# A change to a kernel

A Trainium2 kernel in raw Bass. Each change is traced through the code before it is run; then its result is given, and at the end why.

## The inputs

From the reference program:

~~~python
D_MODEL = 2048
BATCH = 1
SEQ = 256
DEPTH = 2
N_MEM = 256
W_MEM = D_MODEL // 4
W_CONV = (D_MODEL - W_MEM) // 2
W_DIFF = D_MODEL - W_MEM - W_CONV
W_MIX = W_CONV + W_DIFF + W_MEM
CONV_GROUP_DIM = 128
CONV_GROUPS = W_CONV // CONV_GROUP_DIM
CONV_WIDTH = 3
DIFF_V_DIM = 128
DIFF_HALF_DIM = 64
DIFF_HEADS = W_DIFF // DIFF_V_DIM
MEM_HEAD_DIM = 128
MEM_HEADS = W_MEM // MEM_HEAD_DIM
Q_BLOCK = 128
EPS = 1e-6
SPLIT_SIZES = (W_CONV, W_CONV, W_CONV, W_CONV,
               W_DIFF, W_DIFF, W_DIFF, W_DIFF,
               W_MEM, W_MEM)
IN_COLS = sum(SPLIT_SIZES)
DEPTH_2 = 1
HEAD_DIM_A = 64
HQ_A = 16
HKV_A = 4
GQA_GROUP = HQ_A // HKV_A
WINDOW = 128
ROPE_THETA = 10000.0
H_B = 4
DK_B = D_MODEL // 2 // H_B
DV_B = D_MODEL // H_B
GK_RANK = 16
GK_NORMALIZER = 16.0
CHUNK = 64
D_FF = ((8 * D_MODEL // 3 + 255) // 256) * 256
Q_A = HQ_A * HEAD_DIM_A
KV_A = HKV_A * HEAD_DIM_A
QK_B = H_B * DK_B
V_B = H_B * DV_B
IN_COLS_2 = sum(SPLIT_SIZES_2)
def setup_inputs(seed=0):
    out = dict(first_inputs(seed))
    for name, value in second_inputs(seed + 1).items():
        if name != "x":
            out[name + "_2"] = value
    return out
def setup_inputs(seed=0):
    import zlib
    import numpy as np
    out = dict(_drawn_inputs(seed))
    spreads = {}
    factors = {'conv_b': 5.091,
     'diff_q_norm_g': 6.739,
     'diff_k_norm_g': 6.667,
     'lambda_q1': 4.217,
     'lambda_q2': 2.691,
     'lambda_k2': 3.854,
     'diff_head_norm_g': 7.338,
     'mem_norm_g': 8.0,
     'mem_q_norm_g': 8.0,
     'mem_k_norm_g': 8.0,
     'mix_norm_pre_2': 6.053,
     'mix_norm_post_2': 44.014,
     'attn_sinks_2': 64.0,
     'b_gk_2': 5.108,
     'gla_norm_2': 42.31,
     'ffn_norm_pre_2': 36.432,
     'ffn_norm_post_2': 53.999,
     'conv_b_2': 36.984}
    for name, (base, spread) in spreads.items():
        noise = np.random.default_rng([zlib.crc32(name.encode()), seed]).standard_normal(out[name].shape)
        drawn = base * np.exp(spread * noise) if base else spread * noise
        out[name] = jnp.asarray(drawn.astype(out[name].dtype))
    for name, factor in factors.items():
        out[name] = (out[name] * factor).astype(out[name].dtype)
    return out
~~~

## The kernel

This version passes the check below. Parts that the changes do not touch are left out, as marked.

~~~python
from contextlib import ExitStack
import numpy as np
import concourse.bass as bass
from concourse import mybir
F32, F32R, I32 = mybir.dt.float32, mybir.dt.float32r, mybir.dt.int32
ALU, ACT = mybir.AluOpType, mybir.ActivationFunctionType
AX_X = mybir.AxisListType.X
P = 128
T = 256
D = 2048
KT = D // P
EPS = 1e-6
DEPTH = 2
CONV_T, DIFF_T, MEM_T = 6, 6, 4
# ... lines 15 to 17 left out
RING = 4
# ... lines 19 to 30 left out
PARAM_ROWS = {}
# ... lines 32 to 45 left out
A_X, A_B, A_C, A_G, D_Q, D_K, D_V, D_G, M_Q, M_G = 0, 6, 12, 18, 24, 30, 36, 42, 48, 52
MEM_KV = 48
O_A, K_A, V_A = 0, 40, 42
Q_B, K_B = 8, 10
# ... lines 50 to 52 left out
DIFF_SCALE, MEM_SCALE, WIN_SCALE, GLA_SCALE = 64 ** -0.5, 128 ** -0.5, 64 ** -0.5, 1.0 / 16
WINDOW, CHUNK, WIN_HEADS = 128, 64, 16
GLA_HEADS, GLA_DV_T, GLA_DK_T, GK_RANK, GK_DIV = 4, 4, 2, 16, 16.0
# ... lines 56 to 59 left out
def looped(i):
    return not isinstance(i, int)
class Stage:
    def __init__(self, name, source, per_pair, pairs, body, inputs, kind, dst, tiles=2, mod=None,
                 stride=2, beside=None, first=0, layer=0, rstd=None, norm=None):
        self.name, self.source, self.per_pair, self.pairs = name, source, per_pair, pairs
        self.body, self.inputs, self.kind, self.dst = body, inputs, kind, dst
        self.tiles, self.mod, self.stride = tiles, mod, stride
        self.beside, self.first, self.layer = beside, first, layer
# ... lines 69 to 73 left out
        self.then, self.inside = None, 0
# ... lines 75 to 77 left out
        self.unit0, self.pair0 = unit0, pair0
# ... lines 79 to 91 left out
    def __init__(self, layer=0, unit=0, parity=0):
        self.layer, self.unit, self.parity = layer, unit, parity
def make_plan(d):
# ... lines 95 to 151 left out
    for stage in s:
        unit, pair = stage.place(unit, pair)
    by_name = {stage.name: stage for stage in s}
    for name, then, inside in (("mem0", "mem1", 4), ("mem1", "x0", 4), ("out0", "x1", 3),
# ... lines 156 to 161 stand in the diff
    plan.stages, plan.s, plan.mem_in, plan.x_in, plan.y_in = s, by_name, mem_in, x_in, y_in
    plan.h2, plan.oa_in, plan.ob_in, plan.m_in, plan.f_in = h2, oa_in, ob_in, m_in, f_in
    return plan
def end_unit(stage):
    return stage.unit0 + stage.pairs * stage.per_pair
# ... lines 167 to 188 left out
def stage_turns(engine, stage, body, chain=None, links=0):
# ... lines 190 to 242 left out
    for stage in k.stages:
# ... lines 244 to 269 left out
def pe_stage(pe, k, stage):
    operand = k.AH if stage.inputs is None else k.XH
    def turn(i, last):
        for b in range(stage.body):
            bank0 = 2 * ((stage.pair0 + b) % 2)
            wait_from_zero(pe, k.evacuated, i * stage.body + (stage.pair0 + b - 1))
            for q in range(stage.per_pair):
# ... lines 277 to 280 left out
                if stage.inputs is None and b == 0:
                    pe.wait_ge(k.evacuated, stage.pair0 - UK * (stage.per_pair - q - 1))
                pe.wait_ge(k.split_ready, i * stage.units + (stage.unit0 + w + 1))
                for kc in range(UK):
                    for h in range(stage.tiles):
# ... lines 286 to 293 left out
                        mm = pe.matmul(bank[:, 0:T], k.WL[:, w % RING, kc, cols], x[:, 0:T],
                                       start=False, stop=tile == tiles - 1)
                mm.then_inc(k.unit_done, 1)
                if stage.mod is not None and w == min(MOD_AT, stage.units - 1):
                    m = i + stage.mod
                    pe.wait_ge(k.mod_step, MOD_STEPS * m + MOD_STEPS)
                    wait_from_zero(pe, k.mod_done, m)
                    for s in range(2):
                        mm = pe.matmul(k.OU[:, 1, 510 + s:511 + s],
                                       k.MODSUM[:, s * P:s * P + P], k.ONES[:, 0:1],
# ... lines 304 to 309 stand in the diff
                    chunk_sums(pe, k, stage.norm, (i * stage.body + b) // 2 - 1)
                if stage.sums_last is not None and w == 1 and not looped(i) and i == 0:
                    chunk_sums(pe, k, stage.sums_last, 3)
    stage_turns(pe, stage, turn)
    if stage.norm is not None and stage.norm != 2:
        chunk_sums(pe, k, stage.norm, 3)
# ... lines 316 to 337 left out
def act_stage(act, k, stage, chain):
    def gate(i, b, q):
        f = i * stage.body + (stage.dst + b)
        bank = 2 * ((stage.pair0 + b) % 2)
        if q == 1:
            act.wait_ge(k.unit_done, i * stage.units + (stage.unit0 + b * stage.per_pair + 2))
            act.wait_ge(k.evacuated, i * stage.body + (stage.pair0 + b))
            act.activation(k.HIGH[:, 0, :], k.ACC[:, bank, T:2 * T],
                           ACT.Copy).then_inc(k.gate_high, 1)
        elif q == 3:
            act.wait_ge(k.gate_conv, f + 1)
            act.activation(k.SG[:, :], k.CV[:, 0, :], ACT.Silu).then_inc(k.silu_ready, 1)
    def turn(i, last):
        for b in range(stage.body):
            for q in range(stage.per_pair):
                split_ahead(act, k, stage, i, b * stage.per_pair + q, last, act_split)
                act_beside(act, k, stage, i, b * stage.per_pair + q, chain)
                if stage.kind == "ffn":
                    gate(i, b, q)
# ... lines 357 to 365 stand in the diff
            wait_from_zero(act, k.evacuated, i * stage.body + (stage.pair0 + b))
            act.wait_ge(k.unit_done, i * stage.units + (stage.unit0 + (b + 1) * stage.per_pair))
# ... lines 368 to 370 left out
    links = {"diff": 2, "mem": 1, "gla": 1}.get(stage.beside, 0)
    stage_turns(act, stage, turn, chain, links)
    if stage.then is not None:
        for c in range(stage.inside, k.preps[stage.then].chunks):
            act_input_chunk(act, k, k.preps[stage.then], c)
    if stage.norm is not None:
        act_squares(act, k, stage.norm, 3, end_pair(stage))
LINKS = {"plain": 0, "gk": 0, "to_y": 0, "ffn": 8, "times": 1, "gated_add": 2, "residual": 1,
         "add_y": 1}
def dve_stage(dve, k, stage, chain):
    def mod_sums(i):
# ... lines 382 to 384 left out
        dve.tensor_tensor(k.MODS[:, bass.ds(2 * m, 2)], k.OU[:, 1, 510:512],
                          k.PARAM[:, bass.ds(2 * m + (P * group + row), 2)],
                          ALU.add).then_inc(k.mod_done, 1)
    def evacuate(i, b):
# ... lines 389 to 391 left out
        dve.wait_ge(k.high_ready, i * stage.body + (stage.pair0 + b + 1))
        if stage.rstd is not None:
# ... lines 394 to 396 left out
            dve.tensor_tensor(dst, dst, rstd_of(k, stage.rstd).rearrange(
                "p (a t) -> p a t", a=1).broadcast_to([P, 2, T]), ALU.mult).then_inc(k.evacuated, 1)
        elif stage.kind == "plain":
            dve.tensor_tensor(at(k.PR, stage.stride * j + stage.dst, 2), low, high,
                              ALU.add).then_inc(k.evacuated, 1)
        elif stage.kind == "gk":
            dve.tensor_tensor(k.GKL[:, :], low[:, 0], high[:, 0], ALU.add).then_inc(k.evacuated, 1)
        elif stage.kind == "to_y":
            dve.tensor_tensor(at(k.Y, 2 * j, 2), low, high, ALU.add).then_inc(k.evacuated, 1)
        elif stage.kind == "ffn":
            value(i, b, j, low, high)
        else:
            chain.link(dve.tensor_tensor(k.SUM[:, :, :], low, high, ALU.add))
            if stage.kind == "times":
                dst = at(k.PR, 2 * j + G_A, 2)
                dve.tensor_tensor(dst, dst, k.SUM[:, :, :], ALU.mult).then_inc(k.evacuated, 1)
# ... lines 413 to 419 left out
            dve.tensor_tensor(dst, dst, k.SUM[:, :, :], ALU.add).then_inc(k.evacuated, 1)
    def causal_conv(s, f, low, high, done):
        u, cv = k.U[:, s, :], k.CV[:, s, :]
        taps = [P * PARAM_ROWS[f"conv_w_2_{n}"][0] for n in range(3)]
        bias = P * PARAM_ROWS["conv_b_2"][0]
# ... lines 425 to 429 left out
        chain.link(dve.scalar_tensor_tensor(out=cv, in0=u[:, 1:1 + T], scalar=column(taps[1]),
                                            in1=cv, op0=ALU.mult, op1=ALU.add))
# ... lines 432 to 439 left out
    def value(i, b, j, low, high):
# ... lines 441 to 449 left out
        dve.tensor_tensor(lo, value, hi.bitcast(F32), ALU.subtract).then_inc(k.evacuated, 1)
    def turn(i, last):
        for b in range(stage.body):
            for q in range(stage.per_pair):
                w = b * stage.per_pair + q
                if w == 0 and stage.beside in ("diff", "mem") and unit_beside(stage, i) is not None:
                    dve_squares(dve, k, stage.beside, stage.first + i, unit_beside(stage, i))
                split_ahead(dve, k, stage, i, w, last, dve_split)
                if stage.mod is not None and w == min(MOD_AT, stage.units - 1):
                    mod_sums(i)
# ... lines 460 to 470 stand in the diff
                (LINKS[stage.kind] + (stage.rstd is not None)) * stage.body +
                BESIDE_LINKS[stage.beside])
    if stage.then is not None:
        for c in range(stage.inside, k.preps[stage.then].chunks):
            dve_input_chunk(dve, k, k.preps[stage.then], c)
def squares_of(k, n, c):
    first = {1: 24, 6: 40}.get(n, SQUARES) + 4 * c
    return k.PR[:, first:first + 4, :]
# ... lines 479 to 482 left out
def chunk_sums(pe, k, n, c):
    pe.wait_ge(k.squared, 4 * n + c + 1)
    for f in range(4):
        mm = pe.matmul(sums_of(k, n), k.ONES[:, :], squares_of(k, n, c)[:, f, :],
                       start=c + f == 0, stop=c + f == 6)
    if c == 3:
        mm.then_inc(k.summed, 1)
def act_squares(act, k, n, c, pairs=None):
    if pairs is not None:
        act.wait_ge(k.evacuated, pairs)
    source = k.Y if n in (0, 4, 6) else k.X
    act.activation(squares_of(k, n, c), source[:, 4 * c:4 * c + 4, :],
                   ACT.Square).then_inc(k.squared, 1)
def act_rstd(act, k, n, chain):
    out = rstd_of(k, n)
    act.wait_ge(k.summed, n + 1)
    chain.link(act.activation(out, sums_of(k, n), ACT.Ln, scale=1.0 / D, bias=k.EPS[:, 0:1]))
    act.activation(out, out, ACT.Exp, scale=-0.5).then_inc(k.rstd_ready, 1)
# ... lines 501 to 506 left out
def act_input_chunk(act, k, prep, c):
    input_waits(act, k, prep, c)
    if prep.scaled is not None:
        act.wait_ge(k.scaled, 4 * prep.scaled + c + 1)
    if prep.gain is None:
        f = 4 * c
        for first, count in prep.chunk(c):
            last = act.activation(k.XH[:, f:f + count, 0:T], k.PR[:, first:first + count, :],
                                  ACT.Copy)
            f += count
        last.then_inc(k.hi_input, 1)
        return
    for f in range(4 * c, 4 * c + 4):
        if prep.shift is None:
            last = act.activation(k.XH[:, f, 0:T], prep.source(k)[:, f, :], ACT.Copy,
                                  scale=prep.gain(k)[:, f:f + 1])
        else:
            last = act.activation(k.XH[:, f, 0:T], k.PR[:, SCALED + f, :], ACT.Identity,
                                  bias=prep.shift(k)[:, f:f + 1])
    last.then_inc(k.hi_input, 1)
# ... lines 527 to 529 left out
        last = dve.scalar_tensor_tensor(out=k.PR[:, SCALED + f, :], in0=prep.source(k)[:, f, :],
                                        scalar=prep.gain(k)[:, f:f + 1],
                                        in1=rstd_of(k, prep.norm), op0=ALU.mult, op1=ALU.mult)
    last.then_inc(k.scaled, 1)
def dve_input_chunk(dve, k, prep, c):
    dve.wait_ge(k.hi_input, prep.first + c + 1)
    if prep.gain is None:
        f = 4 * c
        for first, count in prep.chunk(c):
            last = dve.tensor_tensor(k.XH[:, f:f + count, T:2 * T],
                                     k.PR[:, first:first + count, :],
                                     k.XH[:, f:f + count, 0:T].bitcast(F32), ALU.subtract)
            f += count
        last.then_inc(k.xh_ready, 1)
        return
    for f in range(4 * c, 4 * c + 4):
        hi = k.XH[:, f, 0:T].bitcast(F32)
        if prep.shift is None:
            last = dve.scalar_tensor_tensor(out=k.XH[:, f, T:2 * T], in0=prep.source(k)[:, f, :],
                                            scalar=prep.gain(k)[:, f:f + 1], in1=hi,
                                            op0=ALU.mult, op1=ALU.subtract)
        else:
            last = dve.scalar_tensor_tensor(out=k.XH[:, f, T:2 * T], in0=k.PR[:, SCALED + f, :],
                                            scalar=prep.shift(k)[:, f:f + 1], in1=hi,
                                            op0=ALU.add, op1=ALU.subtract)
    last.then_inc(k.xh_ready, 1)
# ... lines 556 to 570 left out
def make_preps(plan):
    def param(name, l=0):
        group, row, _ = PARAM_ROWS[name]
        first = P * group + row + KT * l
        return lambda k: k.PARAM[:, first:first + KT]
# ... lines 576 to 610 left out
    keys = k.MK[:, 4 * m.layer + 2 * m.unit + c, :] if kind == "mem" else k.KN[rows, 0, :]
    return q, keys
def pe_scores(pe, k, kind, u, m=None):
    pe.wait_ge(k.qk_ready, u + 1)
    if kind == "mem":
        pe.wait_ge(k.mk_ready, m.layer + 1)
# ... lines 617 to 620 left out
    mm.then_inc(k.scores_ready, 1)
def pe_turn_probs(pe, k, kind, u):
# ... lines 623 to 634 left out
    mm.then_inc(k.turned, 1)
def pe_values(pe, k, kind, u, m=None):
# ... lines 637 to 648 left out
    mm.then_inc(k.pv_ready, 1)
# ... lines 650 to 654 left out
def act_unit_norm(act, k, kind, u, chain):
    act.wait_ge(k.qk_summed, u + 1)
    chain.link(act.activation(k.RS[:, :, :], k.SC[:, 0, :].rearrange("p (a t) -> p a t", a=2),
                              ACT.Ln, scale=1.0 / (64 if kind == "diff" else P),
                              bias=k.EPS[:, 0:1]))
    act.activation(k.RS[:, :, :], k.RS[:, :, :], ACT.Exp, scale=-0.5).then_inc(k.qk_rstd, 1)
def act_exps(act, k, kind, u, sinks=None):
    scale = {"diff": DIFF_SCALE, "mem": MEM_SCALE, "win": WIN_SCALE}[kind]
    act.wait_ge(k.maxed, u + 1)
    for g in range(4):
        source = k.SC[:, g // 2, (g % 2) * T:(g % 2) * T + T] if kind == "mem" else k.PROB[:, g, :]
        last = act.activation(k.PROB[:, g, :], source, ACT.Exp, bias=k.NM[:, g:g + 1],
                              scale=scale, accum_out=k.SM[:, g:g + 1])
    if kind == "win":
        for c in range(2):
            last = act.activation(k.ES[:, 2 * c:2 * c + 2], k.NM[:, 2 * c:2 * c + 2], ACT.Exp,
                                  bias=k.SINKS[:, bass.ds(sinks + c, 1)])
# ... lines 672 to 677 left out
        last = act.activation(k.TURNED[:, :, :], k.SC[:, :, :], ACT.Copy)
    if kind != "mem":
        last = act.activation(k.VT[:, :], k.OU[:, 1, 0:T], ACT.Copy)
    last.then_inc(k.turns_copied, 1)
def dve_maxima(dve, k, kind, u, chain, head=None):
    scale = {"diff": DIFF_SCALE, "mem": MEM_SCALE, "win": WIN_SCALE}[kind]
# ... lines 684 to 687 left out
    else:
        for c in range(2):
            bias, by = (k.DIST, k.NEGS[:, bass.ds(head, 1)]) if kind == "diff" else (k.MASKW, 1.0)
# ... lines 691 to 694 left out
    if kind == "win":
# ... lines 696 to 698 left out
        scale = 1.0
    dve.tensor_scalar(k.NM[:, :], k.MX[:, :], -scale, None, ALU.mult).then_inc(k.maxed, 1)
def dve_probs(dve, k, kind, u, chain, layer=0):
# ... lines 702 to 730 left out
def pe_beside(pe, k, stage, i, w):
    if stage.beside == "gla":
        pe_linear_step(pe, k, stage.first + i, w)
    u, kind = unit_beside(stage, i), stage.beside
# ... lines 735 to 749 left out
    elif w == 7 and kind == "diff":
        pe.wait_ge(k.o_squared, i + (DIFF_T * stage.layer + stage.first + 1))
        pe.matmul(k.OU[:, 1, 0:T], k.ONES[:, :], k.SQ[:, 0, :], start=True,
                  stop=True).then_inc(k.o_summed, 1)
def act_beside(act, k, stage, i, w, chain):
    if stage.beside == "gla":
        act_linear_step(act, k, stage.first + i, w, chain)
    if stage.beside == "mem" and i == MEM_T // 2:
        act_mix_step(act, k, stage, w)
    u, kind = unit_beside(stage, i), stage.beside
# ... lines 760 to 763 left out
    elif w == 4 and kind == "mem" and i == 0:
        act.wait_ge(k.evacuated, stage.pair0)
        act_silu(act, k, M_G, MEM_T)
        act_silu(act, k, D_G, DIFF_T)
        act.preload_act_table_set("natural_log_exp_and_others")
    elif w == (4 if kind == "win" else 3):
# ... lines 770 to 775 stand in the diff
    elif w == 7 and kind == "diff":
        act.wait_ge(k.o_summed, i + (DIFF_T * stage.layer + stage.first + 1))
        chain.link(act.activation(k.SQ[:, 1, :], k.OU[:, 1, 0:T], ACT.Ln, scale=1.0 / P,
                                  bias=k.EPS[:, 0:1]))
        act.activation(k.SQ[:, 1, :], k.SQ[:, 1, :], ACT.Exp, scale=-0.5).then_inc(k.o_rstd, 1)
def dve_beside(dve, k, stage, i, w, chain):
    if stage.beside == "gla":
        dve_linear_step(dve, k, stage.first + i, w, chain)
    if stage.beside == "mem" and i == MEM_T // 2:
        dve_mix_step(dve, k, stage.layer, w, chain)
    u, kind, l = unit_beside(stage, i), stage.beside, stage.layer
# ... lines 787 to 794 left out
    elif w == 2 + late:
        head = 2 * (stage.first + i) if kind == "win" else i + stage.first
# ... lines 797 to 802 stand in the diff
    elif w == 7:
        dve_outputs(dve, k, kind, stage.first + i, u, l)
def pe_memory_keys(pe, k, l):
    pe.wait_ge(k.mk_squared, l + 1)
    pe.wait_ge(k.rstd_ready, 2)
    for c in range(2):
        pe.matmul(k.SC[:, c, :], k.ONES[:, :], k.MKSQ[:, 2 * c:2 * c + 2, :], start=True, stop=True)
    for h in range(MEM_T):
        for kc in range(2):
            mm = pe.transpose(k.OU[:, kc, h * P:h * P + P],
                              k.PR[:, MEM_KV + MEM_T + h, kc * P:kc * P + P], k.IDENT[:, :])
    mm.then_inc(k.mk_summed, 1)
def act_memory_keys(act, k, l, chain):
    act.wait_ge(k.mk_summed, l + 1)
    chain.link(act.activation(k.MKRS[:, :, :], k.SC[:, :, :], ACT.Ln, scale=1.0 / P,
                              bias=k.EPS[:, 0:1]))
# ... lines 819 to 828 stand in the diff
            out=k.MK[:, MEM_T * l + h, :], in0=keys[:, h, :], scalar=k.param("mem_k_norm_g", l),
            in1=k.MKRS[:, h // 2, (h % 2) * T:(h % 2) * T + T], op0=ALU.mult, op1=ALU.mult)
    last.then_inc(k.mk_ready, 1)
    dve.wait_ge(k.mk_ready, l + 1)
# ... lines 833 to 882 stand in the diff
                      tiles_of(k, A_G + UK, rest), ALU.mult).then_inc(k.branches_ready, 1)
    for c in range(1, 4):
        dve_input_chunk(dve, k, k.preps[f"y{l}"], c)
def dve_squares(dve, k, kind, n, u):
    wait_from_zero(dve, k.unit_out, u)
    if kind == "diff":
        for a, first in enumerate((D_Q, D_K)):
            last = dve.tensor_tensor(k.SQ[:, a, :], one(k.PR, n + first), one(k.PR, n + first),
                                     ALU.mult)
    else:
        q = k.PR[:, M_Q + 2 * n:M_Q + 2 * n + 2, :]
        last = dve.tensor_tensor(k.SQ[:, :, :], q, q, ALU.mult)
# ... lines 895 to 903 left out
        last = dve.tensor_copy(k.VS[:, :], one(k.PR, n + D_V))
# ... lines 905 to 913 left out
        last = dve.scalar_tensor_tensor(out=one(k.PR, n + D_Q), in0=k.OU[:, 0, 0:T],
                                        scalar=k.HEADG[:, l:l + 1], in1=k.SQ[:, 1, :],
                                        op0=ALU.mult, op1=ALU.mult)
# ... lines 917 to 927 left out
def pe_rotate(pe, k, j, parity, u):
    pe.wait_ge(k.evacuated, end_pair(k.plan.s["kv_a"]))
    pe.wait_ge(k.turns_copied, u)
    pe.matmul(k.SC[:, 0, 0:T], k.ROT[:, :], k.PR[:, O_A + j, :], start=True, stop=True)
    keys = k.PR[:, K_A + j // 4, :]
# ... lines 933 to 935 left out
def dve_rotate(dve, k, j, chain):
# ... lines 937 to 945 left out
    dve.tensor_copy(k.VS[:, :], k.PR[:, V_A + j // 4, :]).then_inc(k.qk_ready, 1)
# ... lines 947 to 951 left out
def pe_decays(pe, k):
    pe.wait_ge(k.wup_landed, 16)
    pe.wait_ge(k.evacuated, end_pair(k.plan.s["gk"]))
    for t in range(GLA_T):
        mm = pe.matmul(gates_psum(k, t), k.WUP[:, t * P:t * P + P], k.GKL[0:GK_RANK, :],
                       start=True, stop=True)
    mm.then_inc(k.decay_logits, 1)
def pe_linear_step(pe, k, h, w):
    if w == 5:
# ... lines 961 to 965 left out
        for e in range(GLA_DV_T):
            for tb in range(2):
                mm = pe.transpose(k.OU[:, tb, e * P:e * P + P],
                                  k.PR[:, V_B + 4 * h + e, tb * P:tb * P + P], k.IDENT[:, :])
        for c in range(4):
            half, block = slice(64 * (c % 2), 64 * (c % 2) + 64), c // 2
            for d in range(2):
                mm = pe.matmul(k.SC[half, 1, block * CHUNK:block * CHUNK + CHUNK],
# ... lines 974 to 976 left out
        mm.then_inc(k.gla_turned, 1)
    elif w in (8, 10, 12, 14):
        c = (w - 8) // 2
        if c == 0:
            pe.wait_ge(k.gla_copied, h + 1)
            pe.wait_ge(k.gla_masked, h + 1)
        half, block = slice(64 * (c % 2), 64 * (c % 2) + 64), c // 2
        if c:
            pe.wait_ge(k.state_ready, 3 * h + c)
        if c < 3:
            for d in range(2):
                mm = pe.matmul(k.SC[:, d, :], k.KTOK[half, block, d * P:d * P + P],
                               k.VTOK[half, block, :], start=True, stop=True)
            mm.then_inc(k.state_sum, 1)
        for e in range(GLA_DV_T):
            out = k.OU[:, e // 2, (e % 2) * T + c * CHUNK:(e % 2) * T + c * CHUNK + CHUNK]
            mm = pe.matmul(out, k.VTOK[half, block, e * P:e * P + P],
                           k.AT[half, block, :], start=True, stop=c == 0)
            for d in range(2) if c else ():
                mm = pe.matmul(out, k.STATE[:, c % 2, d, e * P:e * P + P],
                               k.QIN[:, d, c * CHUNK:c * CHUNK + CHUNK], start=False,
                               stop=d == 1)
        if c == 3:
            mm.then_inc(k.gla_out, 1)
    elif w == 15:
        pe.wait_ge(k.gla_squared, h + 1)
        for e in range(GLA_DV_T):
            mm = pe.matmul(k.SC[:, 0, 0:T], k.ONES[:, :], k.OSQ[:, e, :], start=e == 0,
                           stop=e == GLA_DV_T - 1)
        mm.then_inc(k.gla_summed, 1)
def act_decays(act, k, chain):
    act.wait_ge(k.logits_biased, 1)
    chain.link(act.activation(k.GTMP[:, :, :], k.DECAY[:, :, :], ACT.Abs))
    chain.link(act.activation(k.GTMP[:, :, :], k.GTMP[:, :, :], ACT.Exp, scale=-1.0))
    act.activation(k.GTMP[:, :, :], k.GTMP[:, :, :], ACT.Ln,
                   bias=k.ONES[:, 0:1]).then_inc(k.softplus_ready, 1)
def act_linear_step(act, k, h, w, chain):
    per, decay = 1.0 / GK_DIV, k.DECAY[:, 2 * h:2 * h + 2, :]
    if w == 0:
# ... lines 1016 to 1020 left out
        act.activation(k.DEND[:, :, :], ends, ACT.Exp, scale=per).then_inc(k.mid_exps, 1)
    elif w == 2:
        act.wait_ge(k.to_end, h + 1)
        act.activation(k.KEND[:, :, :], k.BREL[:, :, :], ACT.Exp, scale=per).then_inc(k.end_exps, 1)
# ... lines 1025 to 1028 left out
    elif w == 14:
        act.wait_ge(k.gla_out, h + 1)
        act.activation(k.OSQ[:, :, :], k.OU[:, :, :].rearrange("p a (b t) -> p (a b) t", b=2),
                       ACT.Square).then_inc(k.gla_squared, 1)
    elif w == 15:
        act.wait_ge(k.gla_summed, h + 1)
        chain.link(act.activation(k.BREL[:, 0, :], k.SC[:, 0, 0:T], ACT.Ln,
                                  scale=1.0 / (GLA_DV_T * P), bias=k.EPS[:, 0:1]))
        act.activation(k.BREL[:, 0, :], k.BREL[:, 0, :], ACT.Exp,
                       scale=-0.5).then_inc(k.gla_rstd, 1)
# ... lines 1039 to 1042 left out
        last = dve.tensor_scalar(k.DECAY[:, t, :], gates_psum(k, t), k.param("b_gk_2", t), None,
                                 ALU.add)
    last.then_inc(k.logits_biased, 1)
    dve.wait_ge(k.softplus_ready, 1)
    chain.link(dve.scalar_tensor_tensor(out=k.DECAY[:, :, :], in0=k.DECAY[:, :, :], scalar=0.0,
                                        in1=k.GTMP[:, :, :], op0=ALU.min, op1=ALU.subtract))
    for t in range(GLA_T):
        last = dve.tensor_tensor_scan(k.DECAY[:, t, :], k.RESET[:, :], k.DECAY[:, t, :], 0.0,
                                      ALU.mult, ALU.add)
    last.then_inc(k.decays_ready, 1)
    dve.wait_ge(k.decays_ready, 1)
def dve_linear_step(dve, k, h, w, chain):
    b = k.DECAY[:, 2 * h:2 * h + 2, :].rearrange("p d (c t) -> p (d c) t", c=4)
    rel = k.BREL[:, :, :].rearrange("p d (c t) -> p (d c) t", c=4)
    q, keys = (k.PR[:, first + 4 * h:first + 4 * h + 2, :] for first in (Q_B, K_B))
# ... lines 1058 to 1060 left out
    elif w == 1:
# ... lines 1062 to 1066 left out
        dve.tensor_tensor(k.KMID[:, :, :], k.KMID[:, :, :], keys, ALU.mult)
    elif w == 2:
# ... lines 1069 to 1071 left out
        dve.tensor_tensor(k.KEND[:, :, :], k.KEND[:, :, :], keys, ALU.mult).then_inc(k.gla_ready, 1)
    elif w == 5:
        dve.wait_ge(k.gla_turned, h + 1)
        dve.copy_predicated(k.AT[:, :, :], k.TRIL[:, :, :].bitcast(I32),
                            k.SC[:, 1, 0:P].rearrange("p (b i) -> p b i",
                                                      b=2)).then_inc(k.gla_masked, 1)
    elif w in (9, 11, 13):
        c = (w - 9) // 2
        dve.wait_ge(k.state_sum, 3 * h + (c + 1))
        for d in range(2):
            new = k.STATE[:, (c + 1) % 2, d, :]
            if c == 0:
                last = dve.tensor_scalar(new, k.SC[:, d, :], 1.0, None, ALU.mult)
# ... lines 1085 to 1089 left out
    elif w == 15:
        dve.wait_ge(k.gla_rstd, h + 1)
        for e in range(GLA_DV_T):
            last = dve.scalar_tensor_tensor(
                out=k.PR[:, 4 * h + V_B + e, :], in0=k.OU[:, e // 2, (e % 2) * T:(e % 2) * T + T],
                scalar=k.param("gla_norm_2", e), in1=k.BREL[:, 0, :], op0=ALU.mult, op1=ALU.mult)
        chain.link(last)
def act_gate(act, k, name, first, function, sem):
    act.wait_ge(k.evacuated, end_pair(k.plan.s[name]))
# ... lines 1099 to 1105 left out
        last = dve.tensor_tensor(tiles, tiles, k.PR[:, OG + 4 * c:OG + 4 * c + 4, :], ALU.mult)
# ... lines 1107 to 1119 left out
def pe_start(pe, k):
    pe.wait_ge(k.consts_ready, 1)
    pe.wait_ge(k.rows_landed, 16 * ROW_LOADS)
    for g in range(PARAM_GROUPS):
        mm = pe.transpose(k.ACC[:, g // 4, (g % 4) * P:(g % 4) * P + P], k.ROWS[:, g, :],
                          k.IDENT[:, :])
    mm.then_inc(k.turned_in, 1)
    pe.wait_ge(k.tokens_landed, 32)
    for r in range(8):
# ... lines 1129 to 1131 left out
        for f in range(4):
            for b in range(2):
                source = k.TOKENS[r // 4][:, b, (4 * (r % 4) + f) * P:(4 * (r % 4) + f + 1) * P]
                first = (f % 2) * T + b * P
                mm = pe.transpose(target[:, f // 2, first:first + P], source, k.IDENT[:, :])
        mm.then_inc(k.turned_in, 1)
# ... lines 1138 to 1176 left out
        last = dve.tensor_scalar(k.HEADG[:, l:l + 1], k.param("diff_head_norm_g", l),
                                 1.0 - LAM_INIT[l], None, ALU.mult)
# ... lines 1179 to 1182 left out
def pool_modulation(pool, k, m, last=False):
    steps = 0
    for q in range(4):
# ... lines 1186 to 1209 left out
        elif not last:
            load_modulation(pool, k, m + 1, q - 2)
    assert steps == MOD_STEPS
def program_gpsimd(pool, k):
    chain = Chain(pool, k.pool_step)
    def select(out, pattern, base, channel, fill, keep):
        chain.link(pool.affine_select(out=out, in_=out, pattern=pattern, base=base,
                                      channel_multiplier=channel, compare_op=keep, fill=fill))
    pool.memset(k.ROWS[:, :, :], 0.0).then_inc(k.rows_cleared, 1)
    pool.memset(k.ONES[:, :], 1.0)
    pool.memset(k.HALVES[:, :], 1.0)
    chain.link(pool.memset(k.IDENT[:, :], 0.0))
    select(k.IDENT[:, :], [[-1, P]], 0, 1, 1.0, ALU.not_equal)
    halves = k.HALVES[:, :].rearrange("p (h m) -> p h m", h=2)
    select(halves, [[-64, 2], [0, 64]], 0, 1, 0.0, ALU.is_ge)
    select(halves, [[64, 2], [0, 64]], 63, -1, 0.0, ALU.is_ge)
    pool.iota(k.DISTI[:, :, :], [[P, 2], [-1, T]], base=0,
              channel_multiplier=1).then_inc(k.dist_raw, 1)
    pool.memset(k.KN[:, 1, 0:1], 0.0).then_inc(k.consts_ready, 1)
    pool.wait_ge(k.c_ready, 1)
    for q in range(2):
        load_modulation(pool, k, 0, q)
    pool_modulation(pool, k, 0)
    with pool.Fori(1, MOD_FIRST_BLOCK) as m:
# ... lines 1234 to 1238 left out
def pool_second_constants(pool, k, chain):
    def select(out, pattern, base, channel, fill, keep):
        chain.link(pool.affine_select(out=out, in_=out, pattern=pattern, base=base,
                                      channel_multiplier=channel, compare_op=keep, fill=fill))
    pool.wait_ge(k.unit_out, units_of(2))
    pool.memset(k.MASKW[:, :, :], 0.0)
    pool.memset(k.RESET[:, :], 1.0)
    pool.memset(k.TRIL[:, :, :], 1.0)
    for m in (k.DUP, k.DUPROT):
        pool.memset(m[:, :, :], 0.0)
    for j in range(32):
        pool.memset(k.FREQ[:, :].rearrange("p (a j) -> p a j", j=32)[:, :, j:j + 1],
                    float(np.float32(10000.0) ** np.float32(-2 * j / 64)))
    chain.link(pool.memset(k.ROT[:, :], 0.0))
    select(k.MASKW[:, :, :], [[P, 2], [-1, T]], 0, 1, NEG, ALU.is_ge)
    select(k.MASKW[:, :, :], [[-P, 2], [1, T]], WINDOW - 1, -1, NEG, ALU.is_ge)
    select(k.RESET[:, :].rearrange("p (c t) -> p c t", c=4), [[0, 4], [1, CHUNK]], 0, 0, 0.0,
           ALU.not_equal)
# ... lines 1257 to 1263 left out
        select(dup[:, :, 0, :], [[0, 2], [-1, 32]], -64 * parity - 32, 1, -1.0, ALU.not_equal)
        select(dup[:, :, 1, :], [[0, 2], [-1, 32]], -64 * parity, 1, 1.0, ALU.not_equal)
    rot = k.ROT[:, :].rearrange("p (h q j) -> p h q j", h=2, q=2)
    select(rot[:, :, 0, :], [[-64, 2], [-1, 32]], -32, 1, -1.0, ALU.not_equal)
    select(rot[:, :, 1, :], [[-64, 2], [-1, 32]], 0, 1, 1.0, ALU.not_equal)
    pool.memset(k.KN[:, 1, 0:1], 0.0).then_inc(k.second_consts, 1)
TWO_PI = (6.28125, float(np.float32(2 * np.pi - 6.28125)),
          float(2 * np.pi - 6.28125 - float(np.float32(2 * np.pi - 6.28125))))
PI_BELOW = 3.1415925
def pe_rotary(pe, k):
    pe.wait_ge(k.second_consts, 1)
    pe.wait_ge(k.pos_ready, 1)
    pe.matmul(k.OU[:, 0, 0:T], k.FREQ[:, :], k.POSF[:, :], start=True,
              stop=True).then_inc(k.angles, 1)
def dve_rotary(dve, k):
    dve.wait_ge(k.small_landed, 32)
    dve.wait_ge(k.second_consts, 1)
    dve.tensor_copy(k.POSF[:, :], k.POSI[:, :]).then_inc(k.pos_ready, 1)
def dve_angles(dve, k, chain):
# ... lines 1283 to 1298 left out
    dve.wait_ge(k.mod_done, KT)
    link(dve.scalar_tensor_tensor(out=k.DERIVED[:, 0, :], in0=k.MODS[:, KT:2 * KT], scalar=1.0,
                                  in1=k.params("mix_norm_pre_2", KT), op0=ALU.add, op1=ALU.mult))
def dve_gains(dve, k, chain):
    dve.wait_ge(k.mod_done, MOD_PAIRS)
# ... lines 1304 to 1314 left out
def pe_end(pe, k):
    for r in range(4):
# ... lines 1317 to 1320 left out
        for f in range(4):
            for b in range(2):
                mm = pe.transpose(target[:, b, f * P:f * P + P],
                                  k.X[:, 4 * r + f, b * P:b * P + P], k.IDENT[:, :])
        mm.then_inc(k.turned_out, 1)
# ... lines 1326 to 1329 left out
FIRST_BLOCK = ("qkv{}", "heads{}a", "heads{}b", "heads{}c")
SECOND_BLOCK = ("q_a", "kv_a", "q_b", "k_b", "v_b0", "v_b1", "gk")
# ... lines 1332 to 1348 stand in the diff
    for name in SECOND_BLOCK:
        pe_stage(pe, k, s[name])
# ... lines 1351 to 1353 left out
    for c in range(4):
        chunk_sums(pe, k, 5, c)
# ... lines 1356 to 1358 left out
def program_scalar(act, k):
    s, p = k.plan.s, k.preps
    chain = Chain(act, k.act_step)
# ... lines 1362 to 1366 left out
    split_ring(act, k, s["mem0"], act_split)
    tables()
    act.wait_ge(k.eps_ready, 1)
# ... lines 1370 to 1383 stand in the diff
        act_mix_end(act, k, l)
        tables()
        products(f"out{l}")
        if l == 0:
            act_rstd(act, k, 2, chain)
    act_rstd(act, k, 3, chain)
# ... lines 1390 to 1413 left out
    act_rstd(act, k, 6, chain)
    for r in (0, 2):
        copy_out(act, k, r, lambda out, in_: act.activation(out, in_, ACT.Copy), k.out_ready)
def program_vector(dve, k):
    s, p = k.plan.s, k.preps
    chain = Chain(dve, k.dve_step)
    def products(name):
        dve_stage(dve, k, s[name], chain)
    dve_start(dve, k, chain)
# ... lines 1423 to 1431 stand in the diff
        dve_mix_end(dve, k, l)
        products(f"out{l}")
# ... lines 1434 to 1456 left out
def make_semaphores(nc, k, ctx):
    def semaphore(name):
        return ctx.enter_context(nc.semaphore(name))
# ... lines 1460 to 1470 left out
    k.evacuated = semaphore("evacuated")
# ... lines 1472 to 1476 left out
    k.rstd_ready = semaphore("rstd_ready")
    k.mod_step = semaphore("mod_step")
    k.mod_sum = semaphore("mod_sum")
    k.mod_done = semaphore("mod_done")
    k.c_ready = semaphore("c_ready")
    k.branches_ready = semaphore("branches_ready")
    k.gate_high = semaphore("gate_high")
    k.gate_conv = semaphore("gate_conv")
    k.conv_ready = semaphore("conv_ready")
    k.silu_ready = semaphore("silu_ready")
    k.qk_ready = semaphore("qk_ready")
    k.qk_squared = semaphore("qk_squared")
    k.qk_summed = semaphore("qk_summed")
# ... lines 1490 to 1503 left out
    k.mk_rstd = semaphore("mk_rstd")
    k.mk_ready = semaphore("mk_ready")
    k.gates_ready = semaphore("gates_ready")
    k.conv_input = semaphore("conv_input")
    k.conv_centre = semaphore("conv_centre")
# ... lines 1509 to 1511 left out
    k.softplus_ready = semaphore("softplus_ready")
# ... lines 1513 to 1519 left out
    k.gla_out = semaphore("gla_out")
    k.gla_squared = semaphore("gla_squared")
    k.gla_summed = semaphore("gla_summed")
    k.gla_rstd = semaphore("gla_rstd")
# ... lines 1524 to 1532 left out
    k.consts_ready = semaphore("consts_ready")
# ... lines 1534 to 1540 left out
    k.second_consts = semaphore("second_consts")
# ... lines 1542 to 1553 left out
def place_buffers(nc, k, ctx):
# ... lines 1555 to 1561 left out
        def put(self, name, shape, dtype=F32, tile=0):
            offset = self.start + tile * size
            nbytes = int(np.prod(shape[1:])) * 4
            assert offset + nbytes <= self.end, name
            return nc.alloc_sbuf_tensor_at(name, shape, dtype, offset=offset)
# ... lines 1567 to 1572 left out
    k.PR = pr.put("PR", [P, IN_T, T])
# ... lines 1574 to 1576 left out
    k.MKSQ = pr.put("MKSQ", [P, MEM_T, T], tile=0)
    k.MKRS = pr.put("MKRS", [P, 2, 2 * T], tile=4)
    k.ROWS = pr.put("ROWS", [P, PARAM_GROUPS, P], tile=48)
    k.LV = pr.put("LV", [P, DEPTH, 4, 64], tile=52)
    k.LP = pr.put("LP", [P, DEPTH * 2, 64], tile=54)
# ... lines 1582 to 1585 left out
    k.KN = y.put("KN", [P, 2, T], tile=2)
    k.SQ = y.put("SQ", [P, 2, T], tile=4)
# ... lines 1588 to 1594 stand in the diff
    k.KEND = y.put("KEND", [P, 2, T], tile=4)
    k.KTOK = y.put("KTOK", [P, 2, T], tile=6)
# ... lines 1597 to 1604 left out
    keys = Region(16 * size)
    k.MK = keys.put("MK", [P, 2 * MEM_T, T])
# ... lines 1607 to 1618 left out
    k.FREQ = keys.put("FREQ", [1, P], tile=11)
# ... lines 1620 to 1640 left out
    k.ONES = small("ONES", [P, P])
# ... lines 1642 to 1659 left out
    k.ACC = ctx.enter_context(nc.psum_tensor("ACC", [P, 4, 2 * T], F32))
    k.SC = ctx.enter_context(nc.psum_tensor("SC", [P, 2, 2 * T], F32))
    k.OU = ctx.enter_context(nc.psum_tensor("OU", [P, 2, 2 * T], F32))
# ... lines 1663 to 1666 left out
    k.plan = make_plan(k.inputs)
    k.stages, k.preps = k.plan.stages, make_preps(k.plan)
# ... lines 1669 to 1675 left out
        k.param = lambda name, l: params(name, 1, l)
# ... lines 1677 to 1706 left out
~~~

## The check

Each version is built for the chip and then run in the instruction-level simulator with its race detector on. The run must end, and the outputs must be finite and agree with the reference within bounds. A version can fail by a data race, a semaphore race, a deadlock, NaN or inf, wrong values, a read of memory that it has not written, or a refusal by the build. The simulator fills memory that was never written with NaN and refuses most reads of bytes that still belong to an earlier tile.

## Change 1, to the kernel above

~~~diff
--- before.py
+++ after.py
@@ -156,6 +156,8 @@
                                ("g_b", "oa", 2), ("branch_a", "ob", 2), ("branch_b", "m", 3)):
         by_name[name].then, by_name[name].inside = then, inside
     by_name["qkv1"].sums_last = 2
+    for l in range(DEPTH):
+        by_name[f"heads{l}c"].inside = 1
     for stage, following in zip(s, s[1:] + [None]):
         stage.next = following
     plan = Plan()
@@ -304,6 +306,14 @@
                                        start=True, stop=True)
                     mm.then_inc(k.mod_sum, 1)
                 pe_beside(pe, k, stage, i, w)
+                if stage.name == "mem0" and (i, w) == (0, 1):
+                    for c in range(4):
+                        chunk_sums(pe, k, 0, c)
+                if stage.name == "qkv0" and not looped(i) and (i, w) == (0, 5):
+                    pe.wait_ge(k.mod_done, 1)
+                    pe_memory_keys(pe, k, 1)
+                if stage.name == "qkv0" and not looped(i) and (i, w) == (0, 7):
+                    pe.wait_ge(k.mk_ready, 2)
                 if stage.name == "out1" and (i, w) == (1, 7):
                     pe_rotary(pe, k)
                 if stage.norm is not None and b % 2 == 0 and q == 3 and i * stage.body + b > 0:
@@ -357,9 +367,16 @@
                 if stage.norm is not None and b % 2 == 0 and q == 2 and i * stage.body + b > 0:
                     act_squares(act, k, stage.norm, (i * stage.body + b) // 2 - 1,
                                 stage.pair0 + i * stage.body + b)
-                if stage.name == "out1" and (i, b, q) == (2, 1, 1):
+                w = b * stage.per_pair + q
+                if stage.name == "mem0" and (i, w) == (0, 1):
+                    act_rstd(act, k, 0, chain)
+                if stage.name == "mem0" and i == 0 and w >= 4:
+                    act_squares(act, k, 1, w - 4)
+                if stage.name == "qkv0" and not looped(i) and (i, w) == (0, 5):
+                    act_memory_keys(act, k, 1, chain)
+                if stage.name == "out1" and (i, w) == (2, 5):
                     act_rotary(act, k)
-                if last and b == stage.body - 1 and q < stage.inside:
+                if last and b == stage.body - 1 and q < stage.inside and stage.then:
                     act_input_chunk(act, k, k.preps[stage.then], q)
             bank = 2 * ((stage.pair0 + b) % 2)
             first = 1 if stage.kind == "ffn" else 0
@@ -460,11 +477,13 @@
                 if stage.kind == "ffn" and q == 2:
                     gate(i, b)
                 dve_beside(dve, k, stage, i, w, chain)
+                if stage.name == "qkv0" and not looped(i) and (i, w) == (0, 6):
+                    dve_memory_keys(dve, k, 1)
                 if stage.name == "out1" and (i, w) == (1, 5):
                     dve_rotary(dve, k)
                 if stage.name == "out1" and (i, w) == (2, 2):
                     dve_angles(dve, k, chain)
-                if last and b == stage.body - 1 and q < stage.inside:
+                if last and b == stage.body - 1 and q < stage.inside and stage.then:
                     dve_input_chunk(dve, k, k.preps[stage.then], q)
             evacuate(i, b)
     stage_turns(dve, stage, turn, chain,
@@ -770,6 +789,8 @@
         act_exps(act, k, kind, u, sinks=2 * (stage.first + i) if kind == "win" else None)
     elif w == (6 if kind == "win" else 5):
         act_copy_turned(act, k, kind, u)
+    elif w == 6 and kind == "mem" and i == 1:
+        act_conv_centre(act, k, stage.layer)
     elif w == 6 and kind == "diff":
         act.wait_ge(k.pv_ready, u + 1)
         act.activation(k.SQ[:, 0, :], k.OU[:, 0, 0:T], ACT.Square).then_inc(k.o_squared, 1)
@@ -797,6 +818,8 @@
         dve_maxima(dve, k, kind, u, chain, head=head)
     elif w == 3 + late:
         dve_probs(dve, k, kind, u, chain, layer=l)
+    elif w == 4 and kind == "mem" and i == 1:
+        dve_conv_input(dve, k, l)
     elif w == 6 and kind == "mem" and i == 1:
         dve.wait_ge(k.gates_ready, 4 * l + 2)
         dve.tensor_tensor(tiles_of(k, D_Q), tiles_of(k, D_Q), tiles_of(k, D_G), ALU.mult)
@@ -819,10 +842,12 @@
     act.activation(k.MV[:, l, :, :], k.OU[:, :, :], ACT.Copy)
     act.activation(k.MKRS[:, :, :], k.MKRS[:, :, :], ACT.Exp,
                    scale=-0.5).then_inc(k.mk_rstd, 1)
-def dve_memory_keys(dve, k, l):
+def dve_key_squares(dve, k, l):
     keys = k.PR[:, MEM_KV:MEM_KV + MEM_T, :]
     dve.wait_ge(k.evacuated, end_pair(k.plan.s[f"mem{l}"]))
     dve.tensor_tensor(k.MKSQ[:, :, :], keys, keys, ALU.mult).then_inc(k.mk_squared, 1)
+def dve_memory_keys(dve, k, l):
+    keys = k.PR[:, MEM_KV:MEM_KV + MEM_T, :]
     dve.wait_ge(k.mk_rstd, l + 1)
     for h in range(MEM_T):
         last = dve.scalar_tensor_tensor(
@@ -833,50 +858,51 @@
 def act_silu(act, k, first, tiles):
     act.activation(k.PR[:, first:first + tiles, :], k.PR[:, first:first + tiles, :],
                    ACT.Silu).then_inc(k.gates_ready, 1)
+def act_conv_centre(act, k, l):
+    act.wait_ge(k.conv_input, l + 1)
+    for f in range(CONV_T):
+        last = act.activation(k.PR[:, A_X + f, :], k.CU[:, f, 1:1 + T], ACT.Identity,
+                              scale=k.param("conv_w", (3 * l + 1) * CONV_T + f),
+                              bias=k.param("conv_b", CONV_T * l + f))
+    last.then_inc(k.conv_centre, 1)
 def act_mix_step(act, k, stage, w):
     l = stage.layer
-    if w == 1:
-        act.wait_ge(k.conv_input, l + 1)
-        for f in range(CONV_T):
-            last = act.activation(k.PR[:, A_X + f, :], k.CU[:, f, 1:1 + T], ACT.Identity,
-                                  scale=k.param("conv_w", (3 * l + 1) * CONV_T + f),
-                                  bias=k.param("conv_b", CONV_T * l + f))
-        last.then_inc(k.conv_centre, 1)
-    elif w == 6:
+    if w == 6:
         act.wait_ge(k.evacuated, end_pair(stage) - 1)
         act_silu(act, k, A_G, UK)
+    elif w == 7:
+        act_input_chunk(act, k, k.preps[f"y{stage.layer}"], 0)
 def act_mix_end(act, k, l):
-    act_input_chunk(act, k, k.preps[f"y{l}"], 0)
     act.wait_ge(k.evacuated, end_pair(k.plan.s[f"heads{l}c"]))
     act_silu(act, k, A_G + UK, CONV_T - UK)
     for c in range(1, 4):
         act_input_chunk(act, k, k.preps[f"y{l}"], c)
 def tiles_of(k, first, count=CONV_T):
     return k.PR[:, first:first + count, :]
+def dve_conv_input(dve, k, l):
+    dve.memset(k.CU[:, :, 0:1], 0.0)
+    dve.memset(k.CU[:, :, T + 1:T + 2], 0.0)
+    dve.tensor_tensor(k.CU[:, :, 1:1 + T], tiles_of(k, A_C), tiles_of(k, A_X),
+                      ALU.mult).then_inc(k.conv_input, 1)
 def dve_mix_step(dve, k, l, w, chain):
-    if w == 0:
-        dve.memset(k.CU[:, :, 0:1], 0.0)
-        dve.memset(k.CU[:, :, T + 1:T + 2], 0.0)
-        dve.tensor_tensor(k.CU[:, :, 1:1 + T], tiles_of(k, A_C), tiles_of(k, A_X),
-                          ALU.mult).then_inc(k.conv_input, 1)
-    elif w in (2, 3):
+    if w in (0, 1):
         dve.wait_ge(k.conv_centre, l + 1)
-        tap = 0 if w == 2 else 2
+        tap = 2 * w
         for f in range(CONV_T):
             last = dve.scalar_tensor_tensor(
                 out=k.PR[:, A_X + f, :], in0=k.CU[:, f, tap:tap + T],
                 scalar=k.param("conv_w", (3 * l + tap) * CONV_T + f), in1=k.PR[:, A_X + f, :],
                 op0=ALU.mult, op1=ALU.add)
         chain.link(last)
-    elif w == 4:
+    elif w == 2:
         chain.link(dve.tensor_tensor(tiles_of(k, A_X), tiles_of(k, A_X), tiles_of(k, A_B),
                                      ALU.mult))
     elif w == 7:
         dve.wait_ge(k.gates_ready, 4 * l + 3)
         dve.tensor_tensor(tiles_of(k, A_X, UK), tiles_of(k, A_X, UK), tiles_of(k, A_G, UK),
                           ALU.mult).then_inc(k.branches_ready, 1)
+        dve_input_chunk(dve, k, k.preps[f"y{l}"], 0)
 def dve_mix_end(dve, k, l):
-    dve_input_chunk(dve, k, k.preps[f"y{l}"], 0)
     dve.wait_ge(k.gates_ready, 4 * l + 4)
     rest = CONV_T - UK
     dve.tensor_tensor(tiles_of(k, A_X + UK, rest), tiles_of(k, A_X + UK, rest),
@@ -1332,17 +1358,12 @@
 def program_tensor(pe, k):
     s, p = k.plan.s, k.preps
     pe_start(pe, k)
-    for c in range(4):
-        chunk_sums(pe, k, 0, c)
     pe_stage(pe, k, s["mem0"])
     for c in range(4):
         chunk_sums(pe, k, 1, c)
     pe_memory_keys(pe, k, 0)
     pe_stage(pe, k, s["mem1"])
-    pe_memory_keys(pe, k, 1)
     for l in range(DEPTH):
-        if l == 0:
-            pe.wait_ge(k.mk_rstd, 2)
         for name in FIRST_BLOCK:
             pe_stage(pe, k, s[name.format(l)])
         pe_stage(pe, k, s[f"out{l}"])
@@ -1370,14 +1391,10 @@
     act_input(act, k, p["mem0"])
     for c in range(4):
         act_squares(act, k, 0, c)
-    act_rstd(act, k, 0, chain)
-    for c in range(4):
-        act_squares(act, k, 1, c)
     products("mem0")
     act_rstd(act, k, 1, chain)
     act_memory_keys(act, k, 0, chain)
     products("mem1")
-    act_memory_keys(act, k, 1, chain)
     for l in range(DEPTH):
         for name in FIRST_BLOCK:
             products(name.format(l))
@@ -1423,9 +1440,10 @@
     split_ring(dve, k, s["mem0"], dve_split)
     dve_input(dve, k, p["mem0"])
     products("mem0")
+    dve_key_squares(dve, k, 0)
     dve_memory_keys(dve, k, 0)
     products("mem1")
-    dve_memory_keys(dve, k, 1)
+    dve_key_squares(dve, k, 1)
     for l in range(DEPTH):
         for name in FIRST_BLOCK:
             products(name.format(l))
@@ -1588,7 +1606,7 @@
     k.RS = y.put("RS", [P, 2, T], tile=6)
     k.PROB = y.put("PROB", [P, 4, T], tile=8)
     k.TURNED = y.put("TURNED", [P, 2, 2 * T], tile=12)
-    k.CU = y.put("CU", [P, CONV_T, T + 2], tile=8)
+    k.CU = y.put("CU", [P, CONV_T, T + 2], tile=0)
     k.GTMP = y.put("GTMP", [P, GLA_T, T], tile=8)
     k.QMID = y.put("QMID", [P, 2, T], tile=0)
     k.KMID = y.put("KMID", [P, 2, T], tile=2)
~~~

### Trace

1. Hunks in order.
- Plan: `heads{l}c` gets `inside = 1`; `then` stays None.
- PE stage: `chunk_sums(0)` moves into mem0 (0,1); `pe_memory_keys(1)` into qkv0 (0,5) behind `mod_done >= 1`; a wait `mk_ready >= 2` at (0,7). Banks SC, OU.
- ACT stage: `act_rstd(0)`, `act_squares(1, 0..3)` and `act_memory_keys(1)` move inside stages; the input chunk gets an `and stage.then` guard.
- DVE stage: `dve_memory_keys(1)` at qkv0 (0,6), with the same guard.
- Beside steps: the convolution input goes to mem i=1, w=4, its centre tap to i=1, w=6, the other taps to i=2, w=0 and 1, the A_B product to w=2. Chunk 0 of `y{l}` moves to w=7.
- `dve_memory_keys` is split; top-level calls are removed.
- CU moves from tile 8 to tile 0 of the Y region.

2. Does `inside = 1` with `then` None index `k.preps[None]`? In the turns, `q < stage.inside and stage.then` stops it; after the turns `if stage.then is not None` stops it. Any use of `inside` in the omitted `input_waits` cannot be seen.

3. mem0, turn 0. `(2, 1, 1)` became `(2, 5)`, so `per_pair` is 4 and w runs 0 to 7 with body 2. At w=1 PE finishes unit 1, then waits `squared` 1 to 4, which ACT posts before `products("mem0")`, and posts `summed` = 1. ACT at w=1 runs `split_ahead` first and then waits `summed >= 1`; PE needs only splits already issued by then. No cycle.
`act_squares(1, w - 4)` gives c = 0..3 in order, so `squared` goes 4 to 8. They write PR tiles 24..39, while mem0 evacuates into 48..55. The removed top-level calls carried the `summed` and `squared` waits, which move with them. `act_rstd(1)` still follows mem0 and PE's `chunk_sums(1)`.

4. Chain count: could the additional ACT links upset a loop? `dve_angles` already links inside an unrolled out1 turn, and the qkv0 insertions are guarded by `not looped(i)`. `qkv1.sums_last` likewise uses `not looped(i) and i == 0`. The body of `stage_turns` is left out.

5. Memory keys of layer 1. DVE after mem1 runs `dve_key_squares(1)`, waiting for mem1's last evacuation and making `mk_squared` 2. PE at qkv0 (0,5) waits `mod_done >= 1`, then `mk_squared >= 2` and `rstd_ready >= 2`. ACT at w=5 waits `mk_summed >= 2`, writes MKRS and MV, and posts `mk_rstd` 2. DVE at w=6 waits that and posts `mk_ready` 2; PE at w=7 waits it. Each engine issues its w=5 or w=6 splits before blocking. DVE's pair 0 evacuation at the end of b=0 needs ACT's evacuation half, which ACT issues before w=4.

6. Why `mod_done`? The transposes fill `OU[:, kc, 0:512]`, and the modulation sums sit at `OU[:, 1, 510:512]`. If m=0 is produced in qkv0 turn 0 at w = MOD_AT, DVE has read it once `mod_done` is 1. The next modulation matmul comes a turn later, after the `mk_ready >= 2` wait, hence after ACT read OU for MV. That also keeps PE out of OU bank 1 while ACT reads it. The Trainium skill's PSUM page makes two engines on one bank and quadrant a collision, and here waits separate them.
Would the wait hang? Only if MOD_AT exceeded 5, since PE would wait before issuing its own m=0 matmul. At MOD_AT = 5 the modulation matmul stands earlier in the same iteration. MOD_AT's value is left out.

7. Are keys, MKSQ or MKRS overwritten by qkv0 pair 0, evacuated before w=5? MKSQ is PR tiles 0..3, MKRS 4..7, keys and values 48..55. The qkv destination is left out; the name and the diff units beside heads suggest tiles from 24 on, which do not meet these. Pair 1 is evacuated after DVE's keys at w=6, and that follows PE's transposes through `mk_rstd`.
Layer 0's MKRS reads are long over when MKRS is rewritten: ACT's wait on `mk_summed` 2 descends from DVE's later `mk_squared`. The removed PE wait on `mk_rstd` 2 is covered by `mk_ready` 2.

8. CU placement. Size is 6 × 258 × 4 = 6192 bytes; a tile is 1024 bytes, so it covers tiles 0..5 and 48 bytes of tile 6: KN (2,3), SQ (4,5), the head of RS (6) and whatever holds 0,1. PROB (8..11) and TURNED (12..15) are free of it, so the attention may still be running.
Does mem unit 1 still need KN, SQ or RS at w=4? SQ fed the sums before `act_unit_norm`, and RS is spent in normalising q. PE's scores had to finish before DVE's maxima at w=2. From w=4 on come the turned probabilities, MV products and output from OU. The SQ step at w=6 and the norm at w=7 are `kind == "diff"` only. The diff users finished before unit 1. The new writes are therefore late enough on the printed lines.

9. Are A_X and A_C present at i=1, w=4? Pairs 0 to 2 of heads c have been evacuated by then. The code's `end_pair(stage) - 1` wait for the first four A_G tiles puts the A_G pairs at 3, 4, 5, so pairs 0 to 2 hold the remaining six tiles of another group. The last three pairs are gates only, so A_X, A_C and A_B are all written. If pair 2 carried a tile of A_X or A_C, the same-engine read after write would lean on waits in omitted split code; the VectorE page says the DRAIN alone does not make that safe. If it is A_B, its reader sits at i=2, w=2, behind `conv_centre`. Open, but not shown as a fault.

10. Convolution order. DVE posts `conv_input` l+1 at w=4; ACT waits for it at w=6 before overwriting A_X, and posts `conv_centre`. DVE waits on that at i=2, w=0 and w=1, with tap = 0 and 2. Each link precedes the next A_X step, and the A_B product at w=2 follows a link. D_Q's product at i=1, w=6 touches other tiles. The ACT branch w=6 does not shadow diff, since it tests `kind == "mem"`.

11. Chunk 0 at i=2, w=7. ACT posts the A_G silu at w=6 after `evacuated` reaches end − 1, which DVE reaches at the end of b=0. DVE at w=7 waits `gates_ready` 4l+3, multiplies, posts `branches_ready`, then waits `hi_input`. ACT's chunk follows at w=7, ahead of its last evacuation; it needs nothing from DVE's last evacuation. XH tiles 0..3 were last read by unit w=4; `input_waits` is called, and even a wait for all of the stage's units could finish, as the splits are already issued. `act_mix_end` retains chunks 1 to 3, so counts match.

12. Later writers of Y tiles 0..6 are out{l} evacuations by DVE, after its CU taps, and ACT's CU read was awaited through `conv_centre`.

13. No printed line gives a fault. The riskiest access is the rewriting of OU's columns 510 and 511 by the moved transposes, closed by `pe.wait_ge(k.mod_done, 1)` with `mk_ready` at w=7. Remaining doubt is MOD_AT above 5 (a hang) and the omitted evacuation order (a race). The forecast is a pass.

Verdict before the run: it passes the check (chance of passing: 71 in 100).

### Result

The version failed with a data race.

~~~text
RaceCondition: Single-core race (core 0)
READ(PR_54) without proper synchronization with prior op WRITE(PR_54) which is DVE instruction #408, but this READ is only synchronized with DVE instructions through #407.
Prior Instruction I-7294 : DVE TensorTensor wait:S[rstd_ready]>=2 out=[dt.float32@PR_54_set+4096:[[14336, 128], [1, 512]]] in=[dt.float32@PR_54_set+4096:[[14336, 128], [1, 512]], dt.float32@RSTD_112_set:[[256, 128], [0, 2], [1, 256]]] op=AluOpType.mult  update:S[evacuated]++1
Current Instruction I-7299 : DVE TensorTensor out=[dt.float32@CU_70_set+1:[[1548, 128], [258, 6], [1, 256]]] in=[dt.float32@PR_54_set+3072:[[14336, 128], [1, 1536]], dt.float32@PR_54_set:[[14336, 128], [1, 1536]]] op=AluOpType.mult  update:S[conv_input]++1
~~~

## Trying a fix

Step 9 left this open. The earlier write (DVE #408) covers PR from element 4096, tiles 16 and 17, the last two of A_C; the later read starts at 3072, tile 12, and takes all six A_C tiles. DVE is known done only through #407. A wait on `evacuated` for pair 2 is needed before `dve_conv_input`.

~~~diff
--- before.py
+++ after.py
@@ -820,4 +820,5 @@
         dve_probs(dve, k, kind, u, chain, layer=l)
     elif w == 4 and kind == "mem" and i == 1:
+        dve.wait_ge(k.evacuated, i * stage.body + (stage.pair0 + 1))
         dve_conv_input(dve, k, l)
     elif w == 6 and kind == "mem" and i == 1:
~~~

At i=1, w=4 the pairs evacuated are pair0 + body + 1, so the wait covers exactly the write of tiles 16 and 17, already issued by the same engine, and cannot hang. A_B and the older A_X tiles are covered too. The risk left is a fault that the race hid: the new CU place against tiles 0 and 1, or chunk 0 at w=7, whose `input_waits` is left out. Both looked ordered. Chance of passing: 80 in 100.

The patched version failed with a data race.

~~~text
RaceCondition: Single-core race (core 0)
WRITE(KN_65) without proper synchronization with prior op READ(CU_70) which is DVE instruction #818, but this WRITE is only synchronized with DVE instructions through #812.
Prior Instruction I-8229 : DVE TensorScalarPtr out=[dt.float32@PR_54_set+512:[[14336, 128], [1, 256]]] in=[dt.float32@CU_70_set+516:[[1548, 128], [1, 256]], dt.float32@PARAM_113_set+84:[[896, 128], [1, 1]], dt.float32@PR_54_set+512:[[14336, 128], [1, 256]]] op0=AluOpType.mult reverse0=False op1=AluOpType.add reverse1=False apply_transpose=False is_tensor_scalar_addr=False is_scalar_tensor_tensor=True is_tensor_tensor_scan=False negate_second_output=False 
Current Instruction I-2877 :  PL Memset wait:S[pool_step]>=18 out=[dt.float32@KN_65_set+256:[[512, 128], [1, 1]]] mode=Const constant=0  update:S[second_consts]++1
~~~

### A second try, on top of the first

The first fault is gone; the run now reaches layer 1, where another that it hid shows. KN starts at Y tile 2, so Pool's `KN[:, 1, 0:1]` lies at byte 3072. With CU at tile 0, the read from element 516 covers bytes 2064 to 3087, over that word. Pool waits only for `unit_out`, which likely ends with i=1, while this tap (DVE #818) comes at i=2; Pool knows DVE only through #812. The zero could spoil a live CU value. The move of CU to tile 0 set this off. This memset only carries `second_consts`, so it needs a word outside CU. `RESET[:, 0:1]` serves: Pool has already written it, `select` made it 0.0, and its scan comes after DVE's wait on `second_consts`. The first such memset, for `consts_ready`, stands at the start.

~~~diff
--- before.py
+++ after.py
@@ -1294,5 +1294,5 @@
     select(rot[:, :, 0, :], [[-64, 2], [-1, 32]], -32, 1, -1.0, ALU.not_equal)
     select(rot[:, :, 1, :], [[-64, 2], [-1, 32]], 0, 1, 1.0, ALU.not_equal)
-    pool.memset(k.KN[:, 1, 0:1], 0.0).then_inc(k.second_consts, 1)
+    pool.memset(k.RESET[:, 0:1], 0.0).then_inc(k.second_consts, 1)
 TWO_PI = (6.28125, float(np.float32(2 * np.pi - 6.28125)),
           float(2 * np.pi - 6.28125 - float(np.float32(2 * np.pi - 6.28125))))
~~~

Pool no longer writes under CU through KN, and the new write repeats the value in place, after the linked selects. Counts and the order of `second_consts` stay, so no wait can hang from this. The risk is another buffer in Y tiles 0 to 6, placed on a left-out line and used late by Pool, or a fault later in layer 1 that this race hid. Layer 0 ran through the same steps, which weighs for a pass. Chance of passing: 80 in 100.

The patched version passed the check.

The run confirms both patches together; the patched version was not run on a chip. The second cures Pool's overlap and gives up no part of the change. Pool could instead wait for `evacuated` of heads1c's last pair, at the price of order. The last try guessed where `unit_out` ends, and the scan's order behind `second_consts` also rests on left-out lines. The first try's "Both looked ordered" watched tiles 0 and 1; KN's word is in tile 3.

## Why change 1 failed

The first rule is the message's: program order on DVE does not order a read after a write. Before the change the product came after pair 3's evacuation, whose chain link likely covered pair 2's multiply.

The VectorE page agrees that DRAIN does not make such a read safe, but says one intervening DVE op removed the staleness it measured. Two memsets stand between here, so for this first fault likely only the checker objects; a chip was not run.

The second fault has its own rule: a buffer may move onto bytes that another engine still writes only if waits order that write against the buffer's own reads and writes of those bytes, however small the write. Engines run on their own, so Pool's memset and the DVE taps have no order without one. Before the change CU started at tile 8, clear of KN, and so Pool's write needed no order against the taps.

The trace in hindsight. Step 9 reached the first place and let it go. It said that, if pair 2 carried a tile of A_X or A_C, the read after write "would lean on waits in omitted split code", and called this "Open, but not shown as a fault". Its "A_X, A_C and A_B are all written" was false as an ordering claim: pair 2's multiply had been issued, but nothing had waited for it.

What was printed weighed more. `dve_conv_input` held two memsets and the product, with no wait, and between it and `evacuate(i, b)` for pair 2 stood only `split_ahead`, whose body is left out. Step 9 had itself cited the page's rule against trusting DRAIN. Which group pair 2 holds is not printed, but a product placed right after the third pair suggested that this pair completes an input. The trace never asked what had protected the old position.

Step 8 listed KN among the buffers under the new CU, then asked only whether the attention still needed them. Step 12 was false: its "Later writers of Y tiles 0..6 are out{l} evacuations by DVE, after its CU taps" named evacuations that write X, not Y, and left out `pool_second_constants`, whose printed last line writes KN from Pool after the units. A search for every use of KN would have shown it. Step 13's "No printed line gives a fault" was false for this second fault; the first also turned on the destination of pair 2, which is left out. Its other doubt, a hang over MOD_AT, did not come about: the patched version passed.

To carry over. To find what orders a read that is moved up to just behind a write on the same DVE queue, look for the semaphore wait that covers that write, through its own increment or that of a later compute instruction on the same engine, or for an explicit drain between the two, and ask which one covered it in the old place. Neither program order nor the DRAIN after every DVE op counts as one. When a buffer is moved, look up every read and write of each name it now overlaps, on all engines, down to one-word memsets that only carry a semaphore.
